# A change to a kernel

A Trainium2 kernel in raw Bass. Each change is traced through the code before it is run; then its result is given, and at the end why.

## The inputs

From the reference program:

~~~python
D_MODEL = 1024
BATCH = 1
SEQ = 256
DEPTH = 2
CTX_LEN = 256
GRID_W = 64
N_EVEN = (DEPTH + 1) // 2
N_ODD = DEPTH // 2
A_GROUPS = 4
A_GROUP_DIM = 128
A_WIDTH = A_GROUPS * A_GROUP_DIM
A_CHUNK = 128
B_HEADS = 4
B_HEAD_DIM = 128
B_WIDTH = B_HEADS * B_HEAD_DIM
B_CONV = 3
GDN_CHUNK = 64
AB_SPLITS = (A_WIDTH, 2 * A_WIDTH, 2 * A_WIDTH + 3 * B_WIDTH, 2 * A_WIDTH + 4 * B_WIDTH,
             2 * A_WIDTH + 4 * B_WIDTH + 2 * B_HEADS)
AB_IN = 2 * A_WIDTH + 4 * B_WIDTH + 4 * B_HEADS
AB_MIX = A_WIDTH + B_WIDTH
C_HEADS = 8
C_NOPE = 128
C_ROPE = 64
C_VDIM = 128
C_Q_LORA = 384
C_KV_LORA = 256
C_IN = C_Q_LORA + C_KV_LORA + C_ROPE
Q_BLOCK = 128
ROPE_THETA = 10000.0
D_FF = 2816
FFN_CONV = 3
EPS = 1e-6
DEPTH_2 = 1
HEAD_DIM = 64
MIX_WIDTH = D_MODEL
N_HEADS_A = (MIX_WIDTH // 2) // HEAD_DIM
N_HEADS_B = (MIX_WIDTH // 2) // HEAD_DIM
D_NOPE = HEAD_DIM
D_ROPE = HEAD_DIM // 2
KV_RANK = 2 * HEAD_DIM
V_DIM = HEAD_DIM
IDX_HEADS = 8
IDX_DIM = HEAD_DIM
TOPK_MAX = 256
def setup_inputs(seed=0):
    out = dict(first_inputs(seed))
    for name, value in second_inputs(seed + 1).items():
        if name != "x":
            out[name + "_2"] = value
    return out
def setup_inputs(seed=0):
    import zlib
    import numpy as np
    out = dict(_drawn_inputs(seed))
    spreads = {}
    factors = {'a_ln_g': 5.429,
     'a_ln_b': 7.828,
     'b_norm_g': 3.759,
     'mla_q_norm_g': 8.0,
     'mla_kv_norm_g': 4.925,
     'kv_norm_g_2': 8.0,
     'norm_cross_g_2': 8.0,
     'norm_mem_g_2': 8.0,
     'norm_mlp_g_2': 9.67,
     'norm_final_g_2': 7.434}
    for name, (base, spread) in spreads.items():
        noise = np.random.default_rng([zlib.crc32(name.encode()), seed]).standard_normal(out[name].shape)
        drawn = base * np.exp(spread * noise) if base else spread * noise
        out[name] = __import__('jax').numpy.asarray(drawn.astype(out[name].dtype))
    for name, factor in factors.items():
        out[name] = (out[name] * factor).astype(out[name].dtype)
    return out
~~~

## The kernel

This version passes the check below. Parts that the changes do not touch are left out, as marked.

~~~python
from contextlib import ExitStack
import concourse.bass as bass
from concourse import mybir
P = 128
D = 1024
KC = D // P
SEQ = 256
T2 = 2 * SEQ
D_FF = 2816
FC = D_FF // P
D_FF_2 = 4096
HEADS = 4
# ... lines 13 to 16 left out
BLOCK = BLOCK_CHUNKS * P
# ... lines 18 to 50 left out
NORMS = [("n1_0", 8, T2), ("n2_0", 8, T2), ("n1_1", 8, T2), ("cq", 3, SEQ), ("ckv", 2, T2), ("mem", 8, SEQ), ("n2_1", 8, SEQ), ("mix", 8, SEQ),
         ("final1", 8, SEQ), ("kv2", 1, SEQ), ("cross", 8, SEQ), ("mlp", 8, SEQ), ("final2", 8, SEQ)]
NORM_I = {n: i for i, (n, _, _) in enumerate(NORMS)}
SPLIT = {"n1_0", "n2_0", "n1_1", "cq", "ckv", "n2_1", "mix", "cross", "mem", "mlp"}
MODULATED = {"n1_0": (0, 0), "n2_0": (0, 3), "n1_1": (1, 0), "n2_1": (1, 3)}
SUMMED = ("n1_0", "n2_0", "n1_1", "n2_1", "mix", "final1", "cross", "mlp", "final2")
EARLY = KC - 2
NORM_C0, NORM_S0 = {}, {}
_c = _s = 0
for _name, _nc, _ in NORMS:
    NORM_C0[_name], NORM_S0[_name] = _c, _s
# ... lines 62 to 67 stand in the diff
def tables():
    import numpy as np
    f = np.float32
    j, i = np.arange(P)[:, None], np.arange(P)[None, :]
    cum = [j <= i, j >= i]
# ... lines 73 to 79 left out
    gdn = np.concatenate([c.astype(f) for c in cum] + [np.where(c, 0, NEG).astype(f) for c in cum] + [(jh == ih).astype(f)]
# ... lines 81 to 92 left out
    cm, sm = rope(np.concatenate([np.floor(t / 64)[:, None] * inv, (t % 64)[:, None] * inv], axis=1), 64)
# ... lines 94 to 102 left out
    late = np.concatenate([perm(64), perm(32), cm, sm, c64, s64, c32, s32, rows(np.where(back >= 0, 0, NEG)),
                           rows(np.where(count > 0, np.log(np.maximum(count, 1)), NEG))], axis=1).astype(f)
    return gdn, late
def lay_out(a):
# ... lines 107 to 110 left out
    def tiles(w, pad=0):
        k, m = w.shape
        b = w.reshape(k // P, P, m // P, P).transpose(2, 1, 0, 3)
        if pad:
            b = np.concatenate([b, z(b.shape[0], P, pad, P)], axis=2)
        return b
    def blocks(w, pad=0):
# ... lines 118 to 124 left out
        b = np.concatenate([b, z(P, n * BLOCK_CHUNKS - m * k, P)], axis=1)
        return b.reshape(P, n, BLOCK).transpose(1, 0, 2)
    def moving(w):
        k, m = w.shape
        b = w.reshape(k // 256, 2, P, m // 512, 512).transpose(3, 0, 2, 1, 4)
        return b.reshape(-1, P, BLOCK)
    def rows_of(w):
        k, m = w.shape
        return w.T.reshape(m // P, P, k)
    def wide(w):
        return np.concatenate([w, z(w.shape[0], -w.shape[1] % P)], axis=1)
# ... lines 136 to 145 left out
    w_in2 = np.concatenate([w2[:, 928:1440], np.tile(w2[:, 1440:1504], (1, 2)), wide(w2[:, 1504:1512]), w2[:, 768:896],
                            w2[:, 512:768], np.tile(w2[:, 896:928], (1, 4)), w2[:, 1512:2536], w2[:, 0:512]], axis=1)
    stream = [blocks(np.concatenate([wi[:, 0:2560], ab, wi[:, 2560:3072]], axis=1)), blocks(a["ab_w_out"][0]),
              blocks(a["ffn_w_up"][0][:, ffn_cols]), blocks(a["ffn_w_down"][0], 2),
              blocks(np.concatenate([mi, mi[:, 640:704]], axis=1)),
              blocks(np.concatenate([uq[:, :, :128].reshape(384, -1), uq[:, :, 128:].reshape(384, -1)], axis=1)),
              blocks(np.ascontiguousarray(ukv[:, :, :128]).reshape(256, -1)), moving(np.ascontiguousarray(ukv[:, :, 128:]).reshape(256, -1)),
              blocks(a["mla_w_out"][0]), blocks(a["ffn_w_up"][1][:, ffn_cols]), blocks(a["ffn_w_down"][1], 2),
              blocks(w_in2), moving(w2[:, 2536:3048]), blocks(kvc[:, :1024]), moving(kvc[:, 1024:]),
# ... lines 155 to 159 left out
    cols = [np.stack([vec(a["c_ctx"]), vec(a["c"][0])], axis=2).reshape(P, -1),
            np.concatenate([vec(a["ada_b"][i]) for i in range(2)], axis=1),
            np.concatenate([vec(a["norm1_g"][i]) for i in range(2)], axis=1),
            np.concatenate([vec(a["norm2_g"][i]) for i in range(2)], axis=1),
            a["b_conv_w"][0].reshape(3, 12, P).transpose(2, 1, 0).reshape(P, -1), dt_bias, a_log,
            vec(a["a_ln_g"][0]), vec(a["a_ln_b"][0]), vec(a["b_norm_g"][0]), vec(a["mla_q_norm_g"][0]), vec(a["mla_kv_norm_g"][0]),
            np.concatenate([a["ffn_conv_w"][i][:, ffn_cols].reshape(3, 2 * FC, P).transpose(2, 1, 0).reshape(P, -1) for i in range(2)], axis=1),
            vec(a["final_g"]), vec(a["norm_mix_g_2"][0]), vec(a["kv_norm_g_2"][0]), vec(a["norm_cross_g_2"][0]),
            vec(a["norm_mem_g_2"][0]), vec(a["norm_mlp_g_2"][0]), vec(a["norm_final_g_2"]), np.full((P, 1), EPS, f), np.ones((P, 1), f)]
    gdn, late = tables()
# ... lines 170 to 177 stand in the diff
        "gdn_tables": gdn, "late_tables": late, "ident": np.eye(P, dtype=f),
        "ws_t": np.ascontiguousarray(a["a_ws"][0].transpose(2, 0, 1)),
        "bs_row": a["a_bs"][0].reshape(1, 512),
        "ln_rows": np.tile(np.concatenate([a["a_ln_g"][0], a["a_ln_b"][0]]), (P, 1)),
        "w_uk": np.ascontiguousarray(a["w_uk_2"][0].reshape(4, P, P).transpose(1, 0, 2)),
# ... lines 183 to 214 left out
def two_blocks_kernel(nc, x_in, mem_in, a_head, a_stream, cond_rows, w_stream, cols, gdn_tables, late_tables, ident, ws_t, bs_row, ln_rows, w_uk, w_uv, out):
# ... lines 216 to 219 left out
    with ctx:
# ... lines 221 to 223 left out
        def place(name, shape, dt=F32):
            size = 4
            for s in shape[1:]:
                size *= s
            size = -(-size // 32) * 32
            t = nc.alloc_sbuf_tensor_at(name, shape, dt, offset=cursor[0])
            cursor[0] += size
            assert cursor[0] <= end, (name, cursor[0] - end)
            return t
# ... lines 233 to 236 left out
        AR = place("a_ring", [P, 2, BLOCK])
        X = place("x", [P, KC, T2])
        C = place("cols_sb", [P, NCOLS])
        MOD = place("mod", [P, 2, 6, KC, 2])
        GM = place("gains", [P, 2, 2, KC, 2])
# ... lines 242 to 246 left out
        tmp_at = cursor[0]
        TMP = place("tmp", [P, KC, T2])
        after_tmp = cursor[0]
        HH = place("h_high", [P, KC, T2], F32R)
        HL = place("h_low", [P, KC, T2], F32R)
# ... lines 252 to 258 stand in the diff
        A32 = place("act", [P, T2])
        cursor[0] = after_tmp
        SQN = place("squares_n1_1", [P, KC, T2])
        cursor[0] = tmp_at + 4 * T2 * 4
        CB1 = place("cond_rows1", [P, 2, D])
        cursor[0] = tmp_at
# ... lines 265 to 298 left out
        CB0 = place("cond_rows0", [P, 2, D])
        PROD0 = place("mod_products0", [P, D])
# ... lines 301 to 306 left out
        S = place("state", [P, 2, HEADS, P])
# ... lines 308 to 373 left out
        def lead(name):
            return 2 if B0[name] < B0["in1"] else 3
        def wh(n):
            return WH[:, slot(n), :] if slot(n) < 2 else WH2[:, slot(n) - 2, :]
        def wl(n):
# ... lines 379 to 385 stand in the diff
        def bank(i, a, b):
            return BK[i][:, 0:a * b].rearrange("p (a b) -> p a b", a=a)
        def col(name, j=0):
            return C[:, COL_AT[name] + j:COL_AT[name] + j + 1]
        def gtab(name, j=0, w=P):
            return GTAB[:, GDN_AT[name] + j * w:GDN_AT[name] + (j + 1) * w]
        def ltab(name, j=0, w=SEQ):
            return LTAB[:, LATE_AT[name] + j * w:LATE_AT[name] + (j + 1) * w]
        def sem(name):
            return ctx.enter_context(nc.semaphore(name))
# ... lines 396 to 401 stand in the diff
        cond_ready, mod_ready, init, m_sum, m_rows, m_acc = map(
            sem, ("cond_ready", "mod_ready", "init", "m_sum", "m_rows", "m_acc"))
        rows_in = [sem(f"rows_in{i}") for i in range(2)]
        n_sq, n_early, n_ss, n_root, n_std, n_bc, n_xn, n_hi, n_lo = map(sem, ("n_sq", "n_early", "n_ss", "n_root", "n_std", "n_bc", "n_xn", "n_hi", "n_lo"))
        conv_mid, conv_done, silu_done, act_done, act_hi, act_lo = map(sem, ("conv_mid", "conv_done", "silu_done", "act_done", "act_hi", "act_lo"))
        dve_step, act_step = sem("dve_step"), sem("act_step")
# ... lines 408 to 410 left out
        G = {n: sem(n) for n in names}
        sc_w, sc_v, sc_s, sc_state, sc_o, sc_out, sc_sd = ([sem(f"{n}{d}") for d in range(2)] for n in (
# ... lines 413 to 415 left out
        A = {n: sem(n) for n in names}
        class Layer:
            def __init__(self, name, heads, key_tiles, per_group, a0, e0, scale):
                self.name, self.heads, self.kt, self.per, self.a0, self.e0 = name, heads, key_tiles, per_group, a0, e0
                self.n, self.scale = 2 * heads, scale
                self.banks = [BK[0], BK[1], PL[0]]
# ... lines 422 to 433 left out
        LAT = slice(SEQ, T2)
        CTX = slice(0, SEQ)
# ... lines 436 to 443 left out
        def rope_at(m):
            return [i for i, tile_ in enumerate(ROPE2_TILES) if tile_ == m - 2]
# ... lines 446 to 472 left out
        HALVES = (slice(0, 64), slice(64, P))
# ... lines 474 to 483 left out
        def _(pe):
# ... lines 485 to 489 left out
            def weights(n, off=0):
                pe.wait_ge(w_low, n + 1 + off)
            def free_bank(t, off=0):
                pe.wait_ge(tile_out, t + 1 + off)
            def tile(n, t, x, width, off=0):
                weights(n, off)
                free_bank(t, off)
                for k in range(KC):
                    w = slice(k * P, (k + 1) * P)
                    last = mm3(PL[t % 2][:, 0:width], wh(n)[:, w], wl(n)[:, w], HH[:, k, x], HL[:, k, x], k == 0, k == KC - 1)
                last.then_inc(pe_done, 1)
            def first_tiles(name, x, width, ready, order=None):
# ... lines 502 to 504 left out
                for j, k in order:
# ... lines 506 to 510 left out
                    w = slice(k * P, (k + 1) * P)
                    last = mm3(PL[(t + j) % 2][:, 0:width], wh(n + j)[:, w], wl(n + j)[:, w], HH[:, k, x], HL[:, k, x], k == 0, k == KC - 1)
# ... lines 513 to 530 left out
                for t in range(NORMS[NORM_I[name]][2] // P):
                    last = mm(BK[0][:, t * P:(t + 1) * P], STD[:, 8 + t:9 + t].to_broadcast([P, P]), ID[:], start=True, stop=True)
                last.then_inc(n_bc, 1)
            def norm(name):
                norm_sum(name)
# ... lines 536 to 551 stand in the diff
            first_tiles("in0", slice(0, T2), T2, h_ready("n1_0"))
            for s in (2, 3):
                tile(s, s, slice(0, T2), T2)
            with pe.Fori(1, 5) as i:
                for s in range(4):
                    tile(s, s, slice(0, T2), T2, 4 * i)
# ... lines 558 to 569 left out
            for t in range(20, 25):
                tile(t, t, slice(0, T2), T2)
# ... lines 572 to 592 left out
            def values_keys(st, k):
                if k in TURNS[st]:
                    tl = TURNS[st].index(k)
                    tok = slice(st * SEQ + tl * P, st * SEQ + (tl + 1) * P)
# ... lines 597 to 601 left out
                    for h in range(HEADS):
                        nc.tensor.transpose(PL[0][:, h * P:(h + 1) * P], QKV[:, 8 + h, tok], ID[:])
                    for h in range(HEADS):
                        last = nc.tensor.transpose(PL[1][:, h * P:(h + 1) * P], QKV[:, 4 + h, tok], ID[:])
                    last.then_inc(G["gv_t"], 1)
            def spatial_gate(k):
                if k in (9, 11):
                    for t in (k - 9, k - 8):
# ... lines 610 to 614 left out
                        for g in range(4):
                            last = nc.tensor.transpose(PL[t % 2][:, g * P:(g + 1) * P], UV[:, 4 + g, t * P:(t + 1) * P], ID[:])
                        last.then_inc(G["vt_t"], 1)
                if k >= 24:
# ... lines 619 to 623 left out
                    mm(PL[t % 2][:], ONES[0:1, :], BS[:], start=True, stop=False)
                    for g in range(4):
                        o = PL[t % 2][:, g * P:(g + 1) * P]
# ... lines 627 to 645 left out
            for st in range(2):
# ... lines 647 to 651 left out
                for q in range(4):
# ... lines 653 to 663 left out
                    if q < 2:
                        tok = slice(st * SEQ + q * P, st * SEQ + (q + 1) * P)
# ... lines 666 to 766 left out
            first_tiles("out0", slice(0, T2), T2, lambda k: (G["y_a"], 4) if k < 4 else (G["y_b"], 2),
# ... lines 768 to 844 left out
            def moving(name, xh, xl, x0, some, toks, per_tile):
                for b in some:
                    n = B0[name] + b
                    weights(n)
                    first, final = b % per_tile == 0, b % per_tile == per_tile - 1
                    for tok in range(toks):
                        t = T0[name] + (b // per_tile) * toks + tok
                        if first:
                            free_bank(t)
                        for kk in range(2):
                            k = 2 * (b % per_tile) + kk
                            x = slice(x0 + tok * P, x0 + (tok + 1) * P)
                            w = slice(kk * 512, (kk + 1) * 512)
                            o = PL[t % 2][:]
                            mm(o, xh[:, k, x], wh(n)[:, w], start=(first and kk == 0), stop=False)
                            mm(o, xh[:, k, x], wl(n)[:, w], start=False, stop=False)
                            last = mm(o, xl[:, k, x], wh(n)[:, w], start=False, stop=(final and kk == 1))
                        last.then_inc(pe_done, 1)
# ... lines 863 to 873 left out
            for b in range(2):
                rotate(ROPE1, 0, (2 * b, 2 * b + 1))
                moving("ukv_v", CKH, CKL, 0, (b,), 4, 1)
# ... lines 877 to 928 left out
            def mla_scores(h, qt, o):
                q, po = slice(qt * P, (qt + 1) * P), 64 * (h % 2)
# ... lines 931 to 949 left out
            def dil_scores(h, qt, o):
                q, po = slice(qt * P, (qt + 1) * P), 64 * (h % 2)
# ... lines 952 to 974 left out
            for b in range(4):
                moving("in2_v", HH, HL, SEQ, (b,), 2, 4)
# ... lines 977 to 984 left out
            for j in range(SIDE):
# ... lines 986 to 989 left out
                else:
                    moving("xv", HH, HL, 0, (j - 8,), 2, 4)
# ... lines 992 to 1010 left out
            def dsa_scores(h, qt, o):
                q, k = slice(qt * P, (qt + 1) * P), slice(0, (1 + qt) * P)
# ... lines 1013 to 1019 left out
            def dsa_out(pair):
                pe.wait_ge(A["ol_out"], pair + 1)
                po = 64 * (pair % 2)
                for i in range(2):
                    last = mm(PL[pair // 2][po:po + 64, i * SEQ:(i + 1) * SEQ], WUV[:, DSA.pairs[pair][i], :], OL[:, pair % 2, i, :], start=True, stop=True)
# ... lines 1025 to 1034 left out
            def cross_scores(h, qt, o):
                q = slice(qt * P, (qt + 1) * P)
# ... lines 1037 to 1048 left out
            def down2(i):
                for m in range(2):
                    t = T0["dn2"] + m
                    free_bank(t, 2 * i)
                    for k in range(32):
                        n, w = B0["dn2"] + 4 * m + k // 8, slice(k % 8 * P, (k % 8 + 1) * P)
# ... lines 1055 to 1058 left out
                        last = mm3(PL[t % 2][:, 0:SEQ], wh(n)[:, w], wl(n)[:, w], AH2[:, k, :], AL2[:, k, :], k == 0, k == 31)
# ... lines 1060 to 1065 left out
        def _(sp):
            def load_w(n, off=0):
                sp.dma_start(RAW[:, n % 4, :], w_stream[n + off]).then_inc(w_landed[n % 4], 16)
            def next_w(s, off=0):
                sp.wait_ge(w_low, s + 1 + off)
                load_w(s + 4, off)
# ... lines 1072 to 1086 stand in the diff
                for s in range(4):
                    next_w(s, 4 * i)
                    load_a(s + 2, 4 * i)
            for s in range(20, 25):
                next_w(s)
# ... lines 1092 to 1096 left out
            with sp.Fori(0, 3) as i:
# ... lines 1098 to 1101 left out
            with sp.Fori(0, FC // 2 - 1) as i:
# ... lines 1103 to 1113 left out
            with sp.Fori(0, left // 4) as i:
# ... lines 1115 to 1118 left out
            for k in range(0, KC, 4):
                sp.wait_ge(n_xn, NORM_C0["final2"] + k + 4)
                sp.dma_start(out[:, k:k + 4, :], X[:, k:k + 4, LAT]).then_inc(out_done, 16)
            sp.wait_ge(out_done, 32)
        @block.gpsimd
        def _(pool):
# ... lines 1125 to 1127 left out
            nc.gpsimd.memset(PROD0[:, 0:1], 0.0).then_inc(m_acc, 1)
            nc.gpsimd.memset(PROD0[:, 1:2], 0.0).then_inc(m_acc, 1)
            def sum_early(*names):
                for k in range(1, EARLY):
                    for j, name in enumerate(names):
# ... lines 1133 to 1137 left out
            sum_early("n1_0")
            pool.wait_ge(mod_ready, 1)
            pool.dma_start(GTAB[:], gdn_tables).then_inc(gdn_in, 16)
            pool.wait_ge(gdn_in, 16)
            pool.wait_ge(m_acc, 2 + 2 * MOD_IN)
            nc.gpsimd.memset(TU[:], 0.0).then_inc(G["u_zero"], 1)
            for st in range(2):
                def decayed(q):
                    tl, z = q // 2, 4 * st + q
                    tok = slice(st * SEQ + tl * P, st * SEQ + (tl + 1) * P)
# ... lines 1148 to 1154 left out
                for k, (lev, q) in enumerate(LEVELS):
# ... lines 1156 to 1181 left out
            pool.dma_start(CB1[:], cond_rows).then_inc(rows_in[1], 16)
# ... lines 1183 to 1186 left out
            pool.dma_start(X[:, :, CTX], mem_in).then_inc(mem_ready, 16)
# ... lines 1188 to 1195 left out
            for i in range(4):
                rows = slice(32 * i, 32 * i + 32)
# ... lines 1198 to 1204 left out
        XF = X[:].rearrange("p a b -> p (a b)")
        MODF = MOD[:].rearrange("p a b c d -> p (a b c d)")
        NORM_OUT = {"cq": (CQH, CQL), "ckv": (CKH, CKL)}
        def norm_src(name, k):
# ... lines 1209 to 1214 left out
            if name == "mem":
                return X[:, k, CTX]
            return X[:, k, :] if NORMS[NORM_I[name]][2] == T2 else X[:, k, LAT]
        def norm_dst(name, k, low):
            if name in NORM_OUT:
                return NORM_OUT[name][low][:, k, :]
            x = CTX if name == "mem" else LAT if NORMS[NORM_I[name]][2] == SEQ else slice(0, T2)
# ... lines 1222 to 1225 left out
        def _(act):
            f = nc.scalar.activation
            steps = [0]
            def link(ins):
                steps[0] += 1
                ins.then_inc(act_step, 1)
                act.wait_ge(act_step, steps[0])
            def split(n, off=0):
                if n >= NBLK:
                    return
                act.wait_ge(w_landed[n % 4], 16 * (n // 4 + 1) + 4 * off)
                if n >= 2:
                    act.wait_ge(pe_done, DONE_BLOCK[slot_before(n)] + off)
                f(wh(n), RAW[:, n % 4, :], ACT.Copy).then_inc(w_high, 1)
            def done(t, off=0):
                act.wait_ge(pe_done, DONE_TILE[t] + off)
# ... lines 1242 to 1259 left out
            def norm_high(name, some=None):
# ... lines 1261 to 1263 left out
                for k in some or range(nch):
                    act.wait_ge(n_xn, NORM_C0[name] + k + 1)
                    if name in MODULATED:
                        layer, part = MODULATED[name]
                        act.wait_ge(mod_ready, {"n1_0": 1, "n2_0": 2}.get(name, 3))
# ... lines 1269 to 1296 left out
            def conv_in(t, k, cv, taps, width, it=0, per=0):
                act.wait_ge(pe_done, DONE_TILE[t] + per * it)
                act.wait_ge(conv_done, cv + k + 1 + per * it)
                n = width // SEQ
                f(XP[:, k % 2, 0:n, 1:SEQ + 1], PL[t % 2][:, 0:width].rearrange("p (s t) -> p s t", s=n), ACT.Copy)
                f(C1[:, k % 2, 0:width], PL[t % 2][:, 0:width], ACT.Identity, scale=C[:, ds(taps + 3 * k + 1 + 3 * per * it, 1)]).then_inc(tile_out, 1)
            act.dma_start(C[:], cols).then_inc(cols_in, 16)
            act.dma_start(ID[:], ident).then_inc(cols_in, 16)
# ... lines 1305 to 1322 stand in the diff
            with act.Fori(0, 2) as i:
                for s in range(4):
                    split(s + 2, 4 * i)
                    done(s, 4 * i)
                    f(UVF[:, ds(s * T2 + 4 * T2 * i, T2)], PL[s % 2][:], ACT.Gelu).then_inc(tile_out, 1)
            with act.Fori(0, 3) as i:
                for s in range(4):
# ... lines 1330 to 1332 left out
                    f(QKVF[:, ds(s * T2 + 4 * T2 * i, T2)], C1[:, s % 2, :], ACT.Silu).then_inc(silu_done, 1)
            act.wait_ge(silu_done, 12)
            def gate_rows():
                done(20)
                act.wait_ge(G["g_rows"], 1)
                f(GA[0:8, :], PL[0][0:8, :], ACT.Identity, bias=C[0:8, COL_AT["dt_bias"]:COL_AT["dt_bias"] + 1])
                link(f(GT[32:40, :], PL[0][32:40, :], ACT.Sigmoid))
                f(SM[:, 2:3], col("one"), ACT.Copy).then_inc(tile_out, 1)
                link(f(GB[0:8, :], GA[0:8, :], ACT.Abs))
                link(f(GB[0:8, :], GB[0:8, :], ACT.Exp, scale=-1.0))
                f(SM[0:8, 4:5], C[0:8, COL_AT["a_log"]:COL_AT["a_log"] + 1], ACT.Exp)
                f(GB[0:8, :], GB[0:8, :], ACT.Ln, bias=C[0:8, COL_AT["one"]:COL_AT["one"] + 1]).then_inc(G["g_in"], 1)
            for t in range(20, 25):
# ... lines 1346 to 1354 left out
                else:
                    done(t)
                    f(GATE[:, t - 21, :], PL[t % 2][:], ACT.Silu).then_inc(tile_out, 1)
# ... lines 1358 to 1361 left out
            def values(st, k):
                for tl, at in enumerate(TURNS[st]):
                    if k - at in (1, 2):
                        y, d = 2 * st + tl, k - at - 1
                        act.wait_ge(G["gv_t"], y + 1)
                        for h in range(HEADS):
                            last = f(VB[:, 2 * tl + d, h, :], PL[0][:, h * P:(h + 1) * P], ACT.Identity, scale=GTOK[:, y, 32 + 4 * d + h:33 + 4 * d + h])
                        last.then_inc(G["gv_vb"], 1)
            def spatial_gate(k):
                if k in (10, 12):
                    for t in (k - 10, k - 9):
                        act.wait_ge(G["vt_t"], t + 1)
                        f(UV[:, 4:8, t * P:(t + 1) * P], PL[t % 2][:].rearrange("p (a b) -> p a b", a=4), ACT.Copy, accum_out=SM[:, 50 + t:51 + t]).then_inc(G["vt_out"], 1)
                if k in (14, 15):
                    act.wait_ge(G["ln_mean"], 1)
                    for t in (2 * k - 28, 2 * k - 27):
                        if t:
                            act.wait_ge(G["ln_sq"], t)
                        f(STD[:].rearrange("p (a b) -> p a b", a=4), UV[:, 4:8, t * P:(t + 1) * P], ACT.Square, bias=SM[:, 54 + t:55 + t], accum_out=SM[:, 58 + t:59 + t]).then_inc(G["ln_sq"], 1)
# ... lines 1381 to 1397 left out
            for st in range(2):
# ... lines 1399 to 1407 left out
                for k in range(4, NSTEP):
# ... lines 1409 to 1411 left out
                    x = slice(0, P) if k < NSTEP - 4 else last_half(k % 4)
# ... lines 1413 to 1436 left out
            def up(layer, ah, width):
# ... lines 1438 to 1444 left out
                def silu(p, i):
                    act.wait_ge(conv_done, cv + 2 * p + 3 + 4 * i)
                    f(SG[:, 0:width], C1[:, 0, 0:width], ACT.Silu).then_inc(silu_done, 1)
# ... lines 1448 to 1450 left out
                def step(i, first=False):
                    f(SM[:, 48:49], col("one"), ACT.Silu)
# ... lines 1453 to 1458 left out
                    if first and layer == 0:
                        act.wait_ge(rows_in[1], 16)
                        f(CB1[:], CB1[:], ACT.Silu).then_inc(cond_ready, 1)
# ... lines 1462 to 1479 left out
            def copy_to(name, flat, width):
                def evac(s, i):
                    done(T0[name] + s, 4 * i)
                    f(flat[:, ds(s * width + 4 * width * i, width)], PL[(T0[name] + s) % 2][:, 0:width], ACT.Copy).then_inc(tile_out, 1)
# ... lines 1484 to 1487 left out
            for m, o in enumerate([CQ[:, 0, :], CQ[:, 1, :], CQ[:, 2, :], CKV[:, 0, :], CKV[:, 1, :], KR[:]]):
                split(B0["in1"] + m + lead("in1"))
                done(T0["in1"] + m)
                f(o, PL[(T0["in1"] + m) % 2][:, 0:o.shape[1]], ACT.Copy).then_inc(tile_out, 1)
# ... lines 1492 to 1503 left out
            def walk(name, place_of, beside=None):
                nb, nt = next((b, t) for s, b, t in STAGES if s == name)
                events = [(DONE_BLOCK[B0[name] + b], 0, b) for b in range(nb)] + [(DONE_TILE[T0[name] + t], 1, t) for t in range(nt)]
                for _, is_tile, j in sorted(events):
                    if is_tile:
                        o = place_of(j)
                        done(T0[name] + j)
                        f(o, PL[(T0[name] + j) % 2][:, 0:o.shape[1]], ACT.Copy).then_inc(tile_out, 1)
# ... lines 1512 to 1526 left out
            def attend(ly, out_bank, out_chunks):
                for a in range(ly.steps):
                    w = ly.kt * P
                    if a < ly.n:
# ... lines 1531 to 1534 left out
                        f(PB[:, r, 0:w], ly.banks[r][:, 0:w], ACT.Exp, scale=ly.scale, bias=SM[:, 20 + r:21 + r], accum_out=SM[:, 24 + r:25 + r]).then_inc(A["at_p"], 1)
# ... lines 1536 to 1545 left out
            def pair_step(ly, a, out_bank, out_chunk):
                if a < ly.n:
# ... lines 1548 to 1550 left out
                    for i in range(2):
                        last = f(PB[:, r, i * SEQ:i * SEQ + w], SX[:, a % 2, i, 0:w], ACT.Exp, bias=SA[:, 1, r, i:i + 1], accum_out=SA[:, 2, r, i:i + 1])
# ... lines 1553 to 1583 left out
            for m in range(22):
                split(B0["in2"] + m + lead("in2"))
                done(T0["in2"] + m)
                f(PJ[:, m, :], PL[(T0["in2"] + m) % 2][:, 0:SEQ], ACT.Copy).then_inc(tile_out, 1)
# ... lines 1588 to 1596 left out
            for b in range(4):
# ... lines 1598 to 1600 left out
                if b == 3:
                    for m in range(2):
                        t = T0["in2_v"] + m
                        done(t)
                        f(VBK[:, m, :], PL[t % 2][:], ACT.Copy).then_inc(tile_out, 1)
# ... lines 1606 to 1608 left out
            for j in range(SIDE):
                if j < 8:
                    split(B0["xk"] + j + lead("xk"))
                    done(T0["xk"] + j)
                    f(KCR[:, j, :], PL[(T0["xk"] + j) % 2][:, 0:SEQ], ACT.Copy).then_inc(tile_out, 1)
                else:
                    split(B0["xv"] + j - 8 + lead("xv"))
                    if j % 4 == 3:
                        for m in (2 * (j // 12), 2 * (j // 12) + 1):
                            t = T0["xv"] + m
                            done(t)
                            f(VC[:, m % 2, m // 2 * 512:(m // 2 + 1) * 512], PL[t % 2][:], ACT.Copy).then_inc(tile_out, 1)
# ... lines 1621 to 1627 left out
            for a in range(DSA.steps):
                pair_step(DSA, a, lambda e: PL[e][:].rearrange("p (c q) -> p c q", c=2), lambda h, e: h[:, e:e + 3:2, LAT])
# ... lines 1630 to 1634 left out
            with act.Fori(0, 8) as i:
                for s in range(4):
# ... lines 1637 to 1640 left out
                    f(C1[:, s % 2, 0:SEQ], PL[t % 2][:, 0:SEQ], ACT.Relu).then_inc(tile_out, 1)
# ... lines 1642 to 1645 left out
        def _(dve):
            v = nc.vector
            steps = [0]
            def link(ins):
                steps[0] += 1
                ins.then_inc(dve_step, 1)
                dve.wait_ge(dve_step, steps[0])
            def low(n, off=0):
                if n >= NBLK:
                    return
                dve.wait_ge(w_high, n + 1 + off)
                v.tensor_tensor(wl(n), RAW[:, n % 4, :], wh(n), ALU.subtract).then_inc(w_low, 1)
            def modulation(first, n, b=None):
                bias = C[:, COL_AT["ada_b"] + first:COL_AT["ada_b"] + first + n].unsqueeze(2).to_broadcast([P, n, 2])
                o = MODF[:, 2 * first:2 * (first + n)].rearrange("p (m s) -> p m s", s=2)
                products = o if b is None else BK[b][:, 0:2 * n].rearrange("p (m s) -> p m s", s=2)
                return v.tensor_tensor(o, products, bias, ALU.add)
            def gains(layer, which):
                at = COL_AT["norm1" if which == 0 else "norm2"] + KC * layer
                g = C[:, at:at + KC].unsqueeze(2).to_broadcast([P, KC, 2])
                return v.scalar_tensor_tensor(GM[:, layer, which, :, :], MOD[:, layer, 3 * which + 1, :, :], 1.0, g, ALU.add, ALU.mult)
            def norm_factor(name):
                i = NORM_I[name]
                nt = NORMS[i][2] // P
                dve.wait_ge(n_root, i + 1)
                v.reciprocal(STD[:, 8:8 + nt], STD[:, 0:nt]).then_inc(n_std, 1)
            def norm(name):
                i = NORM_I[name]
                _, nch, width = NORMS[i]
                if name != "n1_0":
                    norm_factor(name)
# ... lines 1677 to 1687 left out
                for k in range(nch):
                    src = norm_src(name, k)
                    o = TMP[:, k, 0:width] if name in SPLIT else src
                    if name in MODULATED:
                        for x, s in streams(name):
                            ins = v.scalar_tensor_tensor(o[:, x], src[:, x], GM[:, layer, part // 3, k, s:s + 1], BK[0][:, x], ALU.mult, ALU.mult)
                    else:
                        gain = {"cq": "mla_q", "ckv": "mla_kv"}.get(name, name)
                        ins = v.scalar_tensor_tensor(o, src, col(gain, k), BK[0][:, 0:width], ALU.mult, ALU.mult)
# ... lines 1697 to 1701 left out
            def two_norms():
# ... lines 1703 to 1706 left out
                link(v.reciprocal(STD[:, 8:10], STD[:, 0:2]))
# ... lines 1708 to 1711 left out
                link(v.reciprocal(STD[:, 18:20], STD[:, 2:4]))
                v.tensor_tensor(STD[:, 10:12], STD[:, 18:20], STD[:, 8:10], ALU.mult).then_inc(n_std, 1)
                dve.wait_ge(n_bc, i + 2)
                for k in range(KC + 1):
                    if k < KC:
                        v.scalar_tensor_tensor(TMP[:, k, CTX], X[:, k, LAT], gain[:, k:k + 1], BK[0][:, CTX], ALU.mult, ALU.mult).then_inc(n_xn, 1)
# ... lines 1718 to 1727 left out
            def add(name, m, gate, width, it=0, per=0):
# ... lines 1729 to 1731 left out
                for x, s in ([(CTX, 0), (LAT, 1)] if width == T2 else [(LAT, 1)]):
                    o = XF[:, ds(m * T2 + x.start + per * T2 * it, SEQ)]
                    y = PL[t % 2][:, x if width == T2 else CTX]
                    if gate is None:
                        last = v.tensor_tensor(o, o, y, ALU.add)
                    else:
# ... lines 1738 to 1750 stand in the diff
                dve.wait_ge(a_landed[j % 2], 16 * (j // 2 + 1) + 8 * off)
                w = AR[:, j % 2, :]
                for s, o in enumerate((products[:], w)):
                    if s == 0:
                        dve.wait_ge(m_acc, 2 * j + 1 + 2 * off)
                    v.scalar_tensor_tensor(o, w, 1.0, cond[:, s, :], ALU.mult, ALU.mult,
                                           accum_out=MODF[:, ds(2 * (A_FIRST + j) + s + 2 * off, 1)]).then_inc(m_acc, 1)
            dve.wait_ge(cond_ready, 2)
            with dve.Fori(0, 2) as i:
                for s in range(4):
                    low(s + 2, 4 * i)
                    mod_tile(s, CB0, PROD0, 4 * i)
            with dve.Fori(0, 3) as i:
                for s in range(4):
                    low(8 + s + 2, 4 * i)
                    conv(8 + s, s, 0, COL_AT["bconv"], T2, i, 4)
                    mod_tile(8 + s, CB0, PROD0, 4 * i)
            def over_lengths(some):
                for j in some:
                    dve.wait_ge(G["l2_bc"], j + 1)
                    factor = BK[1 + j % 4][:]
                    if j < 4:
                        ins = v.scalar_tensor_tensor(QKV[:, j, :], QKV[:, j, :], P ** -0.5, factor, ALU.mult, ALU.mult)
                    else:
                        ins = v.tensor_tensor(QKV[:, j, :], QKV[:, j, :], factor, ALU.mult)
                    ins.then_inc(G["l2_done"], 1)
            v.memset(GT[:], 0.0).then_inc(G["g_rows"], 1)
            for t in range(20, 24):
                low(t + 2)
                mod_tile(t, CB0, PROD0)
                if t == 21:
                    dve.wait_ge(G["g_in"], 1)
                    link(v.scalar_tensor_tensor(GA[0:8, :], GA[0:8, :], 0.0, GB[0:8, :], ALU.max, ALU.add))
# ... lines 1784 to 1790 left out
            dve.wait_ge(m_acc, 2 + 2 * MOD_IN)
            link(modulation(A_FIRST, MOD_IN))
            gains(0, 1).then_inc(mod_ready, 1)
# ... lines 1794 to 1800 left out
            link(v.tensor_tensor(BE[:], EG[:], GTOK[:, :, 32:40].rearrange("p t (d h) -> p t d h", d=2), ALU.mult))
            dve.wait_ge(G["g_exp"], 2)
            dve.wait_ge(gdn_in, 16)
            def keys(st, k):
                for tl, at in enumerate(TURNS[st]):
                    if k - at in (1, 2):
                        y = 2 * st + tl
                        dve.wait_ge(G["gv_t"], y + 1)
                        for d in range(2):
                            o, factor = ((KBG, BE), (KD, EK))[k - at - 1]
                            last = v.tensor_tensor(o[:, 2 * tl + d, :, :], PL[1][:].rearrange("p (a b) -> p a b", a=HEADS),
                                                   factor[:, y, d, :].unsqueeze(2).to_broadcast([P, HEADS, P]), ALU.mult)
                        last.then_inc(G["gv_k"], 1)
            def spatial_gate(k):
# ... lines 1815 to 1828 left out
                if k >= 24:
# ... lines 1830 to 1832 left out
                    v.tensor_tensor(x, x, PL[t % 2][:].rearrange("p (a b) -> p a b", a=4), ALU.mult).then_inc(G["sp_y"], 1)
# ... lines 1834 to 1836 left out
            def out_norm(st):
                x = slice(st * SEQ, (st + 1) * SEQ)
# ... lines 1839 to 1849 left out
            for st in range(2):
# ... lines 1851 to 1858 left out
                def triangles(q):
# ... lines 1860 to 1865 left out
                    link(v.tensor_tensor(dt, dt, ROWS[q % 2][1][:].rearrange("p (a b) -> p a b", a=HEADS), ALU.mult))
# ... lines 1867 to 1886 left out
                for k, (lev, q) in enumerate(LEVELS):
# ... lines 1888 to 1917 left out
                for k in range(2):
# ... lines 1919 to 1924 left out
                    for d in range(2 if n < 3 else 0):
                        dve.wait_ge(sc_s[d], n + 1)
                        if n:
                            dve.wait_ge(sc_sd[d], n)
                            ins = v.tensor_tensor(S[:, d, :, :], SD[:, d, :, :], bank(2 + d, 4, P), ALU.add)
# ... lines 1930 to 1932 left out
                    for d in range(2):
# ... lines 1934 to 1937 left out
                        ins = v.tensor_copy(o, new) if k == 0 else v.tensor_tensor(o, o, new, ALU.add)
                        ins.then_inc(sc_out[d], 1)
            out_factor(1)
            for t in range(4):
                tok = slice(t * P, (t + 1) * P)
# ... lines 1943 to 1945 left out
            for st, x in enumerate((CTX, LAT)):
# ... lines 1947 to 1954 left out
            def up(layer, ah, al, width):
# ... lines 1956 to 1973 left out
                def step(i, first=False):
# ... lines 1975 to 1983 left out
                    if first and layer == 0:
                        dve.wait_ge(cond_ready, 3)
# ... lines 1986 to 1999 left out
            def down(layer, width):
                name = f"dn{layer}"
                if layer == 0:
                    for m in range(KC):
                        if m == KC - 1:
                            dve.wait_ge(m_acc, 2 + 2 * STREAMED)
                            link(modulation(A_FIRST + MOD_IN + MOD_UP, STREAMED - MOD_IN - MOD_UP))
                            gains(1, 0)
                            gains(1, 1).then_inc(mod_ready, 1)
# ... lines 2009 to 2027 left out
            dve.wait_ge(m_acc, 2 + 2 * (MOD_IN + MOD_UP))
            link(modulation(A_FIRST + MOD_IN, MOD_UP))
            down(0, T2)
            dve.wait_ge(mod_ready, 3)
# ... lines 2032 to 2105 left out
            def index_sum(b):
                for c in index_at(b):
# ... lines 2108 to 2114 left out
                    else:
                        ins = v.scalar_tensor_tensor(ix, rl, WE[:, qt, h:h + 1], ix, ALU.mult, ALU.add)
# ... lines 2117 to 2125 left out
            for j in range(SIDE):
                low((B0["xk"] + j if j < 8 else B0["xv"] + j - 8) + lead("xk"))
                index_sum(4 + j)
                if j == TOP_AT[0]:
                    dve.wait_ge(A["ix_a"], 16)
                    for qt in range(2):
                        ins = v.tensor_tensor(IX[:, qt, 0:(1 + qt) * P], IX[:, qt, 0:(1 + qt) * P], causal[:, qt, 0:(1 + qt) * P], ALU.add)
# ... lines 2133 to 2138 left out
                if j == TOP_AT[-1] + 1:
# ... lines 2140 to 2142 left out
                    for qt in range(2):
                        ins = v.tensor_tensor(AM[:, qt, 0:(1 + qt) * P], AM[:, qt, 0:(1 + qt) * P], causal[:, qt, 0:(1 + qt) * P], ALU.add)
# ... lines 2145 to 2189 left out
~~~

## The check

Each version is built for the chip and then run in the instruction-level simulator with its race detector on. The run must end, and the outputs must be finite and agree with the reference within bounds. A version can fail by a data race, a semaphore race, a deadlock, NaN or inf, wrong values, a read of memory that it has not written, or a refusal by the build. The simulator fills memory that was never written with NaN and refuses most reads of bytes that still belong to an earlier tile.

## Change 1, to the kernel above

~~~diff
--- before.py
+++ after.py
@@ -62,6 +62,7 @@
     _c += _nc
     _s += _nc if _name in SPLIT else 0
 A_FIRST = 16
+A_COLS = 8
 A_ALL = 96
 STREAMED = A_ALL - A_FIRST
 MOD_IN, MOD_UP = 24, 2 * FC
@@ -170,8 +171,8 @@
     return {
         "x_in": np.concatenate([tr(a["ctx"][0]), tr(a["x"][0])], axis=2),
         "mem_in": tr(a["mem_2"][0]),
-        "a_head": moving(a["ada_w"][0][:, :A_FIRST * P]),
-        "a_stream": np.concatenate([rows_of(a["ada_w"][0][:, A_FIRST * P:]), rows_of(a["ada_w"][1])]),
+        "a_head": moving(a["ada_w"][0][:, :A_COLS * P]),
+        "a_stream": np.concatenate([rows_of(a["ada_w"][0][:, A_COLS * P:]), rows_of(a["ada_w"][1])]),
         "cond_rows": np.tile(np.stack([a["c_ctx"], a["c"][0]])[None], (P, 1, 1)),
         "w_stream": np.concatenate(stream),
         "cols": np.ascontiguousarray(np.concatenate(cols, axis=1)),
@@ -252,7 +253,7 @@
         zone = cursor[0]
         cursor[0] = after_tmp
         A16 = place("a_first", [P, A_FIRST, BLOCK])
-        MR = place("mod_rows", [2, 4, 512])
+        MR = place("mod_rows", [2, 2, 512])
         cursor[0] = tmp_at
         C1 = place("conv_mid", [P, 2, T2])
         SG = place("silu_g", [P, T2])
@@ -379,7 +380,7 @@
             return WL[:, slot(n), :] if slot(n) < 2 else WL2[:, slot(n) - 2, :]
         PL = [ctx.enter_context(nc.psum_tensor(f"proj{i}", [P, 512], F32)) for i in range(2)]
         BK = [ctx.enter_context(nc.psum_tensor(f"bank{i}", [P, 512], F32)) for i in range(6)]
-        MROWS = [BK[1], BK[5], PL[0], PL[1]]
+        MROWS = [BK[1], BK[5]]
         ROWS = [(BK[0], BK[1]), (PL[0], PL[1])]
         SUMS = [BK[i] for i in (0, 2, 3, 4)]
         OUT_BANKS = (PL, BK[0:2])
@@ -396,6 +397,8 @@
         cols_in, x_ready, gdn_in, ws_in, late_in, uk_in, mem_ready, out_done = map(
             sem, ("cols_in", "x_ready", "gdn_in", "ws_in", "late_in", "uk_in", "mem_ready", "out_done"))
         a_first = [sem(f"a_first{i}") for i in range(4)]
+        a_rows = [sem(f"a_rows{i}") for i in range(4)]
+        m_front = sem("m_front")
         w_landed = [sem(f"w_landed{i}") for i in range(4)]
         a_landed = [sem(f"a_landed{i}") for i in range(2)]
         w_high, w_low, pe_done, tile_out, a_used = map(sem, ("w_high_ready", "w_low_ready", "pe_done", "tile_out", "a_used"))
@@ -536,16 +539,17 @@
                 norm_spread(name)
             pe.wait_ge(init, 1)
             pe.wait_ge(cond_ready, 1)
-            for g in range(4):
-                pe.wait_ge(a_first[g], 16)
+            for g in range(2):
                 for k in range(KC):
+                    if k % 4 == 0:
+                        pe.wait_ge(a_first[2 * g + k // 4], 16)
                     at = COL_AT["cond"] + 2 * k
                     last = mm(MROWS[g][0:2, :], C[:, at:at + 2], A16[:, 4 * g + k // 2, k % 2 * 512:(k % 2 + 1) * 512], start=(k == 0), stop=(k == KC - 1))
                 last.then_inc(m_sum, 1)
-                if g == 1:
+                if g == 0:
                     norm_sum("n1_0")
             pe.wait_ge(cols_in, 32)
-            for m in range(A_FIRST):
+            for m in range(A_COLS):
                 pe.wait_ge(m_rows, m // 4 + 1)
                 nc.tensor.transpose(BK[1][:, 2 * m:2 * m + 2], MR[0:2, m // 4, m % 4 * P:(m % 4 + 1) * P], ID[0:2, 0:2]).then_inc(a_used, 1)
             norm_spread("n1_0")
@@ -1072,15 +1076,15 @@
             def load_a(j, off=0):
                 if j >= 2:
                     sp.wait_ge(m_acc, 2 * j + 2 * off)
-                sp.dma_start(AR[:, j % 2, :], a_stream[j + off]).then_inc(a_landed[j % 2], 16)
+                sp.dma_start(AR[:, j % 2, :], a_stream[A_FIRST - A_COLS + j + off]).then_inc(a_landed[j % 2], 16)
+            sp.dma_start(CB0[:], cond_rows).then_inc(rows_in[0], 16)
+            sp.dma_start(X[:], x_in).then_inc(x_ready, 16)
             for g in range(4):
-                m = slice(4 * g, 4 * g + 4)
+                m = slice(2 * g, 2 * g + 2)
                 sp.dma_start(A16[:, m, :], a_head[m].rearrange("m p n -> p m n")).then_inc(a_first[g], 16)
-                if g == 0:
-                    sp.dma_start(X[:], x_in).then_inc(x_ready, 16)
+                sp.dma_start(A16[:, A_COLS + 2 * g:A_COLS + 2 * g + 2, :], a_stream[m].rearrange("m p n -> p m n")).then_inc(a_rows[g], 16)
             for n in range(4):
                 load_w(n)
-            sp.dma_start(CB0[:], cond_rows).then_inc(rows_in[0], 16)
             load_a(0)
             load_a(1)
             with sp.Fori(0, 5) as i:
@@ -1305,18 +1309,18 @@
             act.wait_ge(cols_in, 32)
             cond = C[:, COL_AT["cond"]:COL_AT["cond"] + 16]
             f(cond, cond, ACT.Silu).then_inc(cond_ready, 1)
+            act.wait_ge(rows_in[0], 16)
+            f(CB0[:], CB0[:], ACT.Silu).then_inc(cond_ready, 1)
             norm_start("n1_0")
             for k in range(KC):
                 square("n1_0", k, (x_ready, 16))
             norm_root("n1_0")
-            for g in range(4):
-                if g == 3:
+            for g in range(2):
+                if g == 1:
                     split(0)
                     split(1)
                 act.wait_ge(m_sum, g + 1)
                 f(MR[0:2, g, :], MROWS[g][0:2, :], ACT.Copy).then_inc(m_rows, 1)
-            act.wait_ge(rows_in[0], 16)
-            f(CB0[:], CB0[:], ACT.Silu).then_inc(cond_ready, 1)
             for j in range(2):
                 f(SM[:, j:j + 1], col("one"), ACT.Copy).then_inc(tile_out, 1)
             norm_high("n1_0")
@@ -1738,13 +1742,25 @@
                         g = MODF[:, ds((gate * KC + m) * 2 + s + 2 * per * it, 1)]
                         last = v.scalar_tensor_tensor(o, y, g, o, ALU.mult, ALU.add)
                 last.then_inc(tile_out, 1)
-            norm_factor("n1_0")
+            dve.wait_ge(cond_ready, 2)
+            for m in range(A_FIRST - A_COLS):
+                if m % 2 == 0:
+                    dve.wait_ge(a_rows[m // 2], 16)
+                w = A16[:, A_COLS + m, :]
+                for s, o in enumerate((PROD0[:], w)):
+                    if m and s == 0:
+                        dve.wait_ge(m_front, 2 * m - 1)
+                    v.scalar_tensor_tensor(o, w, 1.0, CB0[:, s, :], ALU.mult, ALU.mult,
+                                           accum_out=MODF[:, 2 * (A_COLS + m) + s:2 * (A_COLS + m) + s + 1]).then_inc(m_front, 1)
+                if m == 5:
+                    norm_factor("n1_0")
+            dve.wait_ge(m_front, 2 * (A_FIRST - A_COLS))
+            link(modulation(A_COLS, A_FIRST - A_COLS))
+            gains(0, 0)
             low(0)
             low(1)
-            dve.wait_ge(cond_ready, 1)
-            dve.wait_ge(a_used, A_FIRST)
-            link(modulation(0, A_FIRST, 1))
-            gains(0, 0).then_inc(mod_ready, 1)
+            dve.wait_ge(a_used, A_COLS)
+            modulation(0, A_COLS, 1).then_inc(mod_ready, 1)
             dve.wait_ge(mod_ready, 1)
             norm("n1_0")
             def mod_tile(j, cond, products, off=0):
~~~

### Trace

1. The hunks in order.
- `A_COLS = 8` is new.
- `a_head` is cut at 1024 columns, and `a_stream` starts at column 1024.
- `MR` shrinks to [2, 2, 512].
- `MROWS` becomes `[BK[1], BK[5]]`.
- Semaphores `a_rows[0..3]` and `m_front` are new.
- PE runs two row groups instead of four, with `a_first` waits inside the k loop, `norm_sum` after g = 0, and 8 transposes.
- SP loads `CB0` and `X` first, then two A16 pieces per g. `load_a` is shifted by 8.
- ACT applies Silu to `CB0` before the norm, and does two row copies.
- DVE gains eight pairs of products on `PROD0`, `A16` and `CB0`, with `norm_factor` inside that loop, then two calls of `modulation`.

2. Do the host layouts match the new indices? `moving` of a 1024 by 1024 weight reshapes to (4, 2, 128, 2, 512) and transposes to (2, 4, 128, 2, 512), which gives 8 tiles of [128, 1024]. SP writes tiles 2g and 2g+1 under `a_first[g]`. PE for g = 0, k = 0..3 reads tiles 0 and 1 after `a_first[0]`; k = 4..7 reads 2 and 3 after `a_first[1]`. For g = 1, k = 4..7 it reads tiles 6 and 7 after `a_first[3]`. Every read is covered.

3. `rows_of` gives one [128, 1024] block per 128 output columns. The stream now has 40 + 48 = 88 blocks, the first being column chunk 8. SP loads blocks 2g and 2g+1 into A16 tiles 8+2g and 9+2g, so tile 8+m holds chunk 8+m for m = 0..7. `a_stream[A_FIRST - A_COLS + j + off]` at j = 0 is block 8, chunk 16, which `mod_tile` stores at `2 * (A_FIRST + j)`. The last, j = 79, is block 87, in range. The declaration of the DRAM inputs is left out, so their shapes cannot be checked there.

4. Row groups and banks. PE writes `BK[1]` for g = 0 and increments `m_sum`; ACT waits `m_sum` 1, copies to `MR[0:2, 0, :]` and increments `m_rows`. Group 1 does the same through `BK[5]`. Transpose m = 0 writes `BK[1]` only after `m_rows` 1, hence after ACT's read of that bank. Transpose m = 4 needs 2, and m = 7 reads `MR` row 1, which exists. DVE waits `a_used` 8, exactly the number of transposes, before it reads `BK[1]`.

5. Can the new order wait on itself? PE after group 0 enters `norm_sum`, fed by ACT's squares, which stand before ACT's `m_sum` waits. ACT's `norm_root` needs that sum, then the two row copies follow. DVE's `norm_factor` at m = 5 needs `n_root`, and nothing before that in ACT's printed list needs DVE. PE's `norm_spread` needs `n_std`, which comes from DVE. SP's first DMAs wait on nothing. No cycle appears in the printed lines; the bodies of `norm_start` and `norm_sum` are left out.

6. The products within DVE. For m = 0 there is no `m_front` wait; for m = 1 it is 1; for m = 7 it is 13. The previous product into `PROD0` is increment 2(m-1)+1 = 2m-1, so the rewrite is ordered. With s = 1 the output is `w` itself, read element by element in place, after s = 0 read it. `CB0` is complete and activated: ACT waits `rows_in[0]` 16 and then makes increment 2 of `cond_ready`, which DVE awaits. `a_rows[m // 2]` covers tile 8+m.

7. The accumulators. Columns 2(8+m)+s run from 16 to 31. DVE waits `m_front` 16, all sixteen increments, before `modulation(8, 8)` reads them, and `link` holds until that write completes. `gains(0, 0)` reads `MOD[:, 0, 1]`, columns 16 to 31, which is right. It has no increment of its own, but `mod_ready` 1 sits on a later instruction of the same strict FIFO queue, after `low(0)` and `low(1)`. ACT's shift columns 0 to 15 are written by that signalled instruction.

8. Who else writes `PROD0`? GpSimd: `nc.gpsimd.memset(PROD0[:, 0:1], 0.0).then_inc(m_acc, 1)` and the same on `PROD0[:, 1:2]`. `mod_tile` at j = 0 meets these with `dve.wait_ge(m_acc, 2 * j + 1 + 2 * off)`. The new loop has `if m and s == 0`, and waits on `m_front`, never on `m_acc`. So the first DVE write of `PROD0[:]`, at m = 0, s = 0, covers columns 0 and 1 with no direct wait on the memsets.

9. Is there an indirect order? Before that write DVE waits `cond_ready` 2 and `a_rows[0]` 16. `a_rows[0]` comes from an SP DMA with no wait ahead of it in the printed SP lines. `cond_ready` comes from ACT, which has waited on `cols_in` (its own DMAs of `cols` and `ident`) and `rows_in[0]` (an SP DMA). No GpSimd increment enters any of these.

10. The path through GpSimd would be `sum_early`, then `norm_sum`, then `n_root`, awaited by `norm_factor`. Formerly `norm_factor("n1_0")` was DVE's first call and so preceded every `PROD0` write. Now it stands after the pair at m = 5, after six writes of `PROD0`. Could the left-out Pool lines before the memsets help? They can only delay the memsets; nothing there can make DVE wait, since DVE's and ACT's waits are printed. The Trainium skill's architecture page says engines run in parallel and synchronize only through semaphores, so the two writes to `PROD0[:, 0:2]` are unordered.

11. The remaining places. `mod_ready` 1 still follows all of DVE's A16 reads, so `norm_high` writing over A16's bytes and Pool's load of `GTAB` come later. `m_acc` counts are unchanged, because the new products use `m_front`. Whether `PROD0` shares bytes with a buffer live during the norm depends on placement lines that are left out.

12. Weighing: layouts, counts, banks and waits agree, and the values would probably come out right, since the memsets are tiny and early. But the write-write pair on `PROD0` between GpSimd and VectorE has no order on any printed path, on any schedule, and the run is made with the race detector on. The forecast is a data race at the first product of the new loop.

Verdict before the run: it fails with a data race (chance of passing: 10 in 100).

### Result

The version failed with a data race.

~~~text
RaceCondition: Single-core race (core 0)
WRITE(mod_products0_99) without proper synchronization with prior op WRITE(mod_products0_99) which is Pool instruction #8, but this WRITE is only synchronized with Pool instructions through #4.
Prior Instruction I-7729 :  PL Memset out=[dt.float32@mod_products0_99_set:[[1024, 128], [1, 1]]] mode=Const constant=0  update:S[m_acc]++1
Current Instruction I-10521 : DVE TensorScalarPtr wait:S[a_rows0]>=16 out=[dt.float32@mod_products0_99_set:[[1024, 128], [1, 1024]], dt.float32@mod_55_set+16:[[192, 128], [1, 1]]] in=[dt.float32@a_first_65_set+8192:[[16384, 128], [1, 1024]], 1, dt.float32@cond_rows0_98_set:[[2048, 128], [1, 1024]]] op0=AluOpType.mult reverse0=False op1=AluOpType.mult reverse1=False apply_transpose=False is_tensor_scalar_addr=False is_scalar_tensor_tensor=True is_tensor_tensor_scan=False negate_second_output=False  update:S[m_front]++1
~~~

## Trying a fix

Steps 8 to 10 found this fault: the message's prior write is Pool's column-0 memset of `PROD0` (Pool instruction #8), while the new DVE product is ordered only through #4. The loop needs both memset increments of `m_acc`, since its first product covers columns 0 and 1.

~~~diff
--- before.py
+++ after.py
@@ -1744,4 +1744,5 @@
                 last.then_inc(tile_out, 1)
             dve.wait_ge(cond_ready, 2)
+            dve.wait_ge(m_acc, 2)
             for m in range(A_FIRST - A_COLS):
                 if m % 2 == 0:
~~~

The first two increments of `m_acc` are the Pool memsets, and DVE adds to it only later, in `mod_tile`, so a count of 2 orders both writes before every product. Both memsets precede `sum_early`, and nothing printed makes them depend on the new loop, so a deadlock is unlikely. All later `m_acc` totals stay. The remaining risk is a hidden overlap of `PROD0` with norm buffers, or the bank used by `norm_sum`, both in left-out lines. Chance of passing: 77 in 100.

The patched version passed the check.

The pass confirms that a wait for `m_acc` 2 closes the race and that it lets the run end with right values; the risks named over left-out lines did not show (not run on a chip). The patch cures the fault: it orders both memsets before the first product and gives up only the loop's freedom to start before them. `mod_tile` at j = 0, whose wait is for 1, needs no mend, as it follows on the same engine.

## Why change 1 failed

The deciding rule is the Trainium skill's architecture page: engines run in parallel and synchronize only through semaphores. Before the change, the `n_root` wait of `norm_factor("n1_0")`, DVE's first call, likely carried Pool's order through `sum_early`; that rests partly on left-out lines.

On a chip likely nothing goes wrong (not run): no printed line reads `PROD0`, only `accum_out` is used. Its placement and some Pool lines are left out.

The trace in hindsight. The forecast was right, by the reported cause. Steps 8 to 10 decided it. Step 8 is inexact where `mod_tile` at j = 0 "meets these": its value is 2 * 0 + 1 = 1, so that wait alone covers one of two memsets. The other numbers recount: 8 tiles, 88 blocks, last block 87, columns 16 to 31, `m_front` 13 at m = 7. Step 9 finds no GpSimd order at all, while the message counts Pool as ordered through #4; printed lines do not explain that. The patched version's pass supports the closings of steps 2 to 7 in the simulator. Steps 3, 5 and 11 leaned on left-out lines, and said so.

To carry over. When work on a scratch buffer is moved ahead of a wait on the same engine, list every other engine's reads and writes of that buffer, dummy memsets included, and check that the remaining waits order each one that conflicts with the moved work.
